# A change to a kernel

A Trainium2 kernel in raw Bass. Each change is traced through the code before it is run; then its result is given, and at the end why.

## The inputs

From the reference program:

~~~python
D_MODEL = 1024
BATCH = 1
SEQ = 256
DEPTH = 2
N_A_LAYERS = DEPTH // 2
N_B_LAYERS = DEPTH - N_A_LAYERS
N_DENSE_LAYERS = (DEPTH + 1) // 2
N_MOE_LAYERS = DEPTH // 2
HGRN_EXPAND = 128
HGRN_HEADS = D_MODEL // HGRN_EXPAND
HGRN_DK = HGRN_EXPAND
HGRN_DV = D_MODEL // HGRN_HEADS
HGRN_CHUNK = 64
SWA_HEAD_DIM = 64
SWA_Q_HEADS = D_MODEL // SWA_HEAD_DIM
SWA_KV_HEADS = 4
SWA_GROUP = SWA_Q_HEADS // SWA_KV_HEADS
WINDOW = 128
REL_BUCKETS = 32
REL_MAX_DIST = 128
D_FF_DENSE = 2816
N_EXPERTS = 8
TOP_K = 2
D_FF_EXPERT = 3584
MOE_BLOCK = 256
NORM_EPS = 1e-6
kernel_name = 'hybrid_hgrn2_swa_yoco_moe'
_drawn_inputs = setup_inputs
def setup_inputs(seed: int = 0) -> dict:
    key = jax.random.key(seed)
    ks = jax.random.split(key, 24)
    D = D_MODEL
    f32 = jnp.float32
    def w(k, shape, fan_in):
        return jax.random.normal(k, shape, f32) * (fan_in ** -0.5)
    def gain(k, shape):
        return 1.0 + 0.05 * jax.random.normal(k, shape, f32)
    q_width = SWA_Q_HEADS * SWA_HEAD_DIM
    kv_width = 2 * SWA_KV_HEADS * SWA_HEAD_DIM
    return {
        'x': jax.random.normal(ks[0], (BATCH, SEQ, D), f32),
        'hgrn_w_in': w(ks[1], (N_A_LAYERS, D, 4 * D), D),
        'hgrn_lb': 0.1 * jax.random.normal(ks[2], (DEPTH + 1, D), f32),
        'hgrn_gnorm': gain(ks[3], (N_A_LAYERS, HGRN_DV)),
        'hgrn_w_out': w(ks[4], (N_A_LAYERS, D, D), D),
        'swa_w_q': w(ks[5], (N_B_LAYERS, D, q_width), D),
        'swa_q_gain': gain(ks[6], (N_B_LAYERS, SWA_HEAD_DIM)),
        'swa_sink': jax.random.normal(ks[7], (N_B_LAYERS, SWA_Q_HEADS), f32),
        'swa_w_o': w(ks[8], (N_B_LAYERS, q_width, D), q_width),
        'kv_norm': gain(ks[9], (D,)),
        'kv_w': w(ks[10], (D, kv_width), D),
        'k_gain': gain(ks[11], (SWA_HEAD_DIM,)),
        'rel_bias': 0.5 * jax.random.normal(ks[12], (REL_BUCKETS, SWA_Q_HEADS), f32),
        'attn_norm': gain(ks[13], (DEPTH, D)),
        'ffn_norm': gain(ks[14], (DEPTH, D)),
        'ffn_w_gate': w(ks[15], (N_DENSE_LAYERS, D, D_FF_DENSE), D),
        'ffn_w_up': w(ks[16], (N_DENSE_LAYERS, D, D_FF_DENSE), D),
        'ffn_w_down': w(ks[17], (N_DENSE_LAYERS, D_FF_DENSE, D), D_FF_DENSE),
        'moe_router': w(ks[18], (N_MOE_LAYERS, D, N_EXPERTS), D),
        'moe_w_gate': w(ks[19], (N_MOE_LAYERS, N_EXPERTS, D, D_FF_EXPERT), D),
        'moe_w_up': w(ks[20], (N_MOE_LAYERS, N_EXPERTS, D, D_FF_EXPERT), D),
        'moe_w_down': w(ks[21], (N_MOE_LAYERS, N_EXPERTS, D_FF_EXPERT, D), D_FF_EXPERT),
    }
def setup_inputs(seed=0):
    import zlib
    import numpy as np
    out = dict(_drawn_inputs(seed))
    spreads = {}
    factors = {}
    for name, (base, spread) in spreads.items():
        noise = np.random.default_rng([zlib.crc32(name.encode()), seed]).standard_normal(out[name].shape)
        drawn = base * np.exp(spread * noise) if base else spread * noise
        out[name] = jnp.asarray(drawn.astype(out[name].dtype))
    for name, factor in factors.items():
        out[name] = (out[name] * factor).astype(out[name].dtype)
    return out
~~~

## The kernel

This version passes the check below. Parts that the changes do not touch are left out, as marked.

~~~python
import math
from contextlib import ExitStack
import numpy as np
import concourse.bass as bass
from concourse import mybir
P = 128
D = 1024
KT = D // P
T = 256
TT = T // P
HEADS, HD = 8, 128
CH = 64
NCH = T // CH
QH, KVH, AD = 16, 4, 64
# ... lines 15 to 17 left out
FF = 2816
# ... lines 19 to 23 left out
CW = 2048
RAW, SPLIT = 6, 3
LEAD = 2
N_IN, N_OUT, N_FF, N_DOWN, N_K, N_Q, N_V, N_O = 16, 4, 2 * FF // 256, FF // 256, 1, 4, 1, 4
C_OUT = N_IN
C_FF = C_OUT + N_OUT
C_DOWN = C_FF + N_FF
C_KV = C_DOWN + N_DOWN
C_Q = C_KV + N_K
C_V = C_Q + N_Q
C_O = C_V + N_V
C_MOE = C_O + N_O
CAP, GRPS, GTOK = 96, 3, 32
SUPERS = ((0, 512), (2048, 384))
N_UP, N_DN = 4 * KT, FE // 256
UP_RING, DN_RING = RAW + 2, 7
# ... lines 40 to 67 left out
def build_program(nc, a, out):
# ... lines 69 to 78 left out
    for part in (1, 0, 2, 3):
# ... lines 80 to 85 left out
    for half in range(2):
# ... lines 87 to 90 left out
    def up_source(e, i):
        sup, half, kt = i // (2 * KT), i // KT % 2, i % KT
        at, n = SUPERS[sup]
# ... lines 94 to 102 left out
    with ctx:
        def sb(stack, name, shape, dt=f32):
            return stack.enter_context(nc.sbuf_tensor(name, shape, dt))
# ... lines 106 to 111 left out
        ht_hi = sb(ctx, "ht_hi", [P, KT, T], f32r)
        ht_lo = sb(ctx, "ht_lo", [P, KT, T], f32r)
# ... lines 114 to 141 left out
        w_hi = sb(dense, "w_hi", [P, SPLIT, CW], f32r)
        w_lo = sb(dense, "w_lo", [P, SPLIT, CW], f32r)
        s = ExitStack()
        fT = sb(s, "fT", [P, HEADS, T])
        qT = sb(s, "qT", [P, HEADS, T])
        gT = sb(s, "gT", [P, HEADS, T])
        eT = sb(s, "eT", [P, HEADS, T])
        q_from = [sb(s, f"q_from{j}", [P, HEADS, NCH - 1 - j, CH]) for j in range(NCH - 1)]
        val = sb(s, "val", [P, TT, D])
        og = sb(s, "og", [P, TT, D])
# ... lines 152 to 157 left out
        mid_hi = sb(s, "mid_hi", [P, FF // P, T], f32r)
        mid_lo = sb(s, "mid_lo", [P, FF // P, T], f32r)
# ... lines 160 to 162 left out
        s = ExitStack()
        bias_rev = sb(s, "bias_rev", [P, QH, 2 * P])
        vt = sb(s, "vt", [P, TT, 256])
        kT = sb(s, "kT", [P, KVH, T])
        aqT = sb(s, "aqT", [P, QH // 2, T])
# ... lines 168 to 173 stand in the diff
        pairs = ExitStack()
# ... lines 175 to 181 stand in the diff
        mx = sb(s, "mx", [P, KVH, TT, GRP])
        negm = sb(s, "negm", [P, KVH, TT, GRP])
        sinkd = sb(s, "sinkd", [P, KVH, TT, GRP])
        rsum = sb(s, "rsum", [P, KVH, TT, GRP])
        s.close()
# ... lines 187 to 189 left out
        xT = sb(ctx, "xT", [P, GRPS, KT, GTOK])
        sel = sb(ctx, "sel", [P, TT, CAP])
        xr = sb(ctx, "xr", [P, GRPS, D // 4])
# ... lines 193 to 197 left out
        yb = sb(ctx, "yb", [CAP, D])
# ... lines 199 to 201 left out
        end_selT = sb(ctx, "end_selT", [CAP, T])
# ... lines 203 to 205 left out
        hidT = [sb(s, f"hidT{i}", [P, GRPS, n // GTOK, GTOK]) for i, (at, n) in enumerate(SUPERS)]
        s.close()
        hnT = sb(ctx, "hnT", [P, KT, T])
# ... lines 209 to 226 left out
        banks = [ctx.enter_context(nc.psum_tensor(f"bank{i}", [P, 512], f32)) for i in range(8)]
# ... lines 228 to 230 left out
        split_ready = sem("split_ready")
        chunk_used = sem("chunk_used")
# ... lines 233 to 253 left out
        h_part = sem("h_part")
        part_done = sem("part_done")
        fresh_turned = sem("fresh_turned")
        fresh_hi = sem("fresh_hi")
        fresh_lo = sem("fresh_lo")
# ... lines 259 to 290 left out
        mid_split = sem("mid_split")
# ... lines 292 to 340 left out
        def split_view(buf, c, width):
            return buf[:, c % SPLIT, :].rearrange("p (k c) -> p k c", c=width)
        def up_slot(i):
            k = i % UP_RING
            return raw[:, (C_MOE + k) % RAW, :] if k < RAW else up_more[:, k - RAW, :]
        LOGIT_BANKS = ([banks[2], banks[3], banks[0]], [banks[4], banks[5], banks[1]])
        PAIR_BANKS = [banks[0], banks[1], banks[4], banks[5]]
        HGRN_OUT = [[banks[2], banks[3]], [banks[0], banks[1]]]
# ... lines 349 to 354 stand in the diff
        END_BANKS = [banks[1], banks[2], banks[5], banks[0]]
        TURN0 = TURN_ATT
        H_MOE = 8
        RAW_TURN = {(0, 0): banks[1], (0, 1): banks[5], (1, 0): banks[6], (1, 1): banks[7]}
# ... lines 359 to 367 left out
        def _(sp):
            for t in range(TT):
                sp.dma_start(h[:, t, :], a["x"][0][P * t:P * t + P, :]).then_inc(x_loaded[t], 16)
            loads = [
                (const[:, K_HOT:K_END], a["shape_constants"][:, K_HOT:K_END]),
                (rel[:, :], a["rel_bias"]),
                (gain_row[:, :], a["ffn_norm"][1:2, :].to_broadcast([P, D])),
# ... lines 375 to 379 left out
            for c, src in enumerate(stream):
# ... lines 381 to 385 left out
                if c >= RAW:
                    sp.wait_ge(split_ready, c - RAW + 1)
                dst = raw[:, c % RAW, :].rearrange("p (k c) -> p k c", k=src.shape[1])
                if c == 0:
                    sp.dma_start(dst[:, 0:4, :], src[:, 0:4, :]).then_inc(first_full, 16)
                    sp.dma_start(dst[:, 4:8, :], src[:, 4:8, :]).then_inc(raw_full[0], 16)
                else:
                    sp.dma_start(dst, src).then_inc(raw_full[c % RAW], 16)
# ... lines 394 to 399 left out
            def load_down(e, i, used):
# ... lines 401 to 403 left out
                dst = dn[:, i % DN_RING, :].rearrange("p (k c) -> p k c", k=2)
                sp.dma_start(dst, down_source(e, i)).then_inc(dn_full[i % DN_RING], 16)
            for i in range(RAW):
                sp.wait_ge(split_ready, C_MOE - RAW + i + 1)
                load_up(0, i, None)
            sp.wait_ge(chunk_used, C_MOE)
            sp.wait_ge(h_part, 3 * 4)
# ... lines 411 to 435 left out
            for t in range(TT):
                for half in range(2):
                    cut = slice(512 * half, 512 * half + 512)
                    sp.wait_ge(combined, 2 * t + half + 1)
                    sp.dma_start(out[0][P * t:P * t + P, cut], h[:, t, cut]).then_inc(stored, 16)
            sp.wait_ge(stored, 16 * TT * 2)
        @block.gpsimd
        def _(pool):
# ... lines 444 to 464 left out
            for t in range(TT):
                if t == 1:
                    for half in range(2):
                        pool.wait_ge(h_part, H_MOE + 2 + half + 1)
                        cut = slice(512 * half, 512 * half + 512)
                        by_block = lambda row: row.rearrange("p (m c i) -> p m c i", c=4, i=GTOK)
                        nc.gpsimd.tensor_tensor(xs[:, 1, :].rearrange("p (c m i) -> p m c i", c=4, i=GTOK)[:, 4 * half:4 * half + 4],
                                                by_block(h[:, 1, cut]), by_block(gain_row[:, cut]), MUL).then_inc(gained, 1)
# ... lines 473 to 476 left out
            pool.wait_ge(chunk_used, C_MOE)
# ... lines 478 to 493 left out
            for t in range(TT):
                for i in range(2):
                    at = bass.IndirectOffsetOnAxis(ap=early_slot[:, t, i:i + 1], axis=0)
                    nc.gpsimd.indirect_dma_start(out=early[:, t, i, :], out_offset=None, in_=slot_rows, in_offset=at).then_inc(fetched[t][i], 16)
# ... lines 498 to 506 left out
        def _(act):
# ... lines 508 to 514 left out
            def round_chunk(c, slot_raw, raw_count, slot):
                act.wait_ge(raw_full[slot_raw], raw_count)
                if not (isinstance(c, int) and c < SPLIT):
                    act.wait_ge(chunk_used, c - (SPLIT - 1))
                nc.scalar.activation(w_hi[:, slot, :], raw[:, slot_raw, :], ACT.Copy).then_inc(hi_ready, 1)
            def round_to(c_last):
                while nxt[0] <= c_last:
                    c = nxt[0]
                    round_chunk(c, c % RAW, 16 * (c // RAW + 1), c % SPLIT)
                    nxt[0] += 1
# ... lines 525 to 539 stand in the diff
                                               scale=cols[:, gain_at + kt:gain_at + kt + 1])
                ins.then_inc(fresh_hi, 1)
            def turn_split(hi, u):
                act.wait_ge(turned, ta[0] + 1)
                bank = turn[ta[0] % 2]
                nc.scalar.activation(hi[:, 2 * u:2 * u + 2, :], bank[:, :].rearrange("p (k t) -> p k t", k=2),
# ... lines 546 to 549 left out
            for dst, src in ((vecs[0:16, :], a["ffn_norm"].rearrange("l (r c) -> (l r) c", c=P)),
                             (vecs[16:24, :], a["kv_norm"].rearrange("(r c) -> r c", c=P)),
                             (vecs[24:48, :], a["hgrn_lb"].rearrange("l (r c) -> (l r) c", c=P))):
                act.dma_start(dst, src).then_inc(vecs_loaded, 16)
# ... lines 554 to 557 left out
            norm_stats(0, [0])
            def round_x(pairs):
                for u in pairs:
                    act.wait_ge(fresh_turned, u + 1)
                    for k in range(2):
                        kt = 2 * u + k
                        ins = nc.scalar.activation(ht_hi[:, kt, :], FRESH_1[u][:, T * k:T * k + T], ACT.Copy,
                                                   scale=cols[:, kt:kt + 1])
                    ins.then_inc(fresh_hi, 1)
            half_chunk = lambda buf, part: buf[:, 0, 1024 * part:1024 * part + 1024]
# ... lines 568 to 570 left out
            nc.scalar.activation(half_chunk(w_hi, 0), half_chunk(raw, 0), ACT.Copy).then_inc(first_hi, 1)
            round_x((2, 3))
            act.wait_ge(raw_full[0], 16)
            nc.scalar.activation(half_chunk(w_hi, 1), half_chunk(raw, 1), ACT.Copy).then_inc(hi_ready, 1)
# ... lines 575 to 582 left out
            for c in range(N_IN):
                round_to(c + LEAD)
                if c >= 8:
                    act.wait_ge(chunk_used, c + 1)
# ... lines 587 to 591 left out
                bank = proj_bank(c)
                part, i = divmod(c, 4)
# ... lines 594 to 597 left out
                elif part >= 2:
                    dst = val if part == 2 else og
# ... lines 600 to 609 left out
                if c == 10:
                    act.wait_ge(q_scaled, 1)
                    nc.scalar.activation(flatT(eT), flatT(gT), ACT.Exp, scale=-1.0).then_inc(expk_ready, 1)
# ... lines 613 to 615 left out
            act.dma_start(slot_rows.rearrange("(n p) d -> p n d", p=P),
                          a["shape_constants"][:, K_ZERO:K_ZERO + D].unsqueeze(1).to_broadcast([P, blocks, D])).then_inc(rows_zeroed, 16)
# ... lines 618 to 627 left out
            round_to(C_OUT + 2)
            pair_squares(2)
            head_roots(8, 4, HD, 3)
            turn_split(ht_hi, 0)
            turn_split(ht_hi, 1)
            pair_squares(3)
            head_roots(12, 4, HD, 4)
# ... lines 635 to 644 stand in the diff
                round_to(g + LEAD)
                act.wait_ge(gate_scaled, b + 1)
                nc.scalar.activation(ff_silu[:, b % 2, :], ff_silu[:, b % 2, :], ACT.Silu).then_inc(silu_ready, 1)
                round_to(g + 1 + LEAD)
                act.wait_ge(hid_ready, b + 1)
                nc.scalar.activation(mid_hi[:, 2 * b:2 * b + 2, :], ff_hid[:, b % 2, :].rearrange("p (k t) -> p k t", k=2),
                                     ACT.Copy).then_inc(mid_rounded, 1)
            round_to(C_KV)
            norm_stats(2, [0])
            for group in GROUPS:
                fresh_round(kv_hi, 32, 8, group)
            round_to(C_Q)
            for j, group in enumerate(GROUPS):
                act.wait_ge(fresh_lo, LO_KV + j + 1)
                fresh_round(ht_hi, 8, 8, group)
            norm_stats(2, [1])
# ... lines 661 to 665 left out
            act.wait_ge(chunk_used, C_KV + 1)
            act.wait_ge(rstd_ready, 3)
            for t in range(TT):
                mine = tok_rstd[:, 2, t:t + 1]
                keys = banks[0][:, 256 * t:256 * t + 256]
                nc.scalar.activation(kk[:, t, :], keys, ACT.Copy, scale=mine).then_inc(kv_out, 1)
                nc.scalar.activation(ksq[:, t, :], keys, ACT.Square, scale=mine).then_inc(kv_out, 1)
# ... lines 673 to 675 left out
            def query_roots(half):
                for t in range(TT):
                    if t == 0:
                        act.wait_ge(tile_done, half + 1)
                    else:
                        act.wait_ge(chunk_used, C_Q + 2 * half + 2)
                    nc.scalar.activation(xs[:, t, 512 * half:512 * half + 512], banks[2 + 2 * half + t][:, :],
                                         ACT.Square, scale=tok_rstd[:, 2, t:t + 1]).then_inc(sq_ready, 1)
# ... lines 684 to 695 left out
            for g in range(KVH):
# ... lines 697 to 709 left out
                if g == 0:
                    act.wait_ge(chunk_used, C_V + 1)
                    for t in range(TT):
                        nc.scalar.activation(vt[:, t, :], banks[1][:, 256 * t:256 * t + 256], ACT.Copy,
                                             scale=tok_rstd[:, 2, t:t + 1]).then_inc(kv_out, 1)
# ... lines 715 to 720 left out
            def rows_copy(group):
                t, half = group
                act.wait_ge(raw_turned, 2 * t + half + 1)
                nc.scalar.activation(hnT[:, 4 * half:4 * half + 4, P * t:P * t + P],
                                     RAW_TURN[group][:, :].rearrange("p (k t) -> p k t", k=4), ACT.Copy).then_inc(rows_turned_act, 1)
# ... lines 726 to 732 left out
            nc.scalar.activation(xs[:, 1, :], xs[:, 1, :], ACT.Copy, scale=tok_rstd[:, 3, 1:2]).then_inc(hn_ready[1], 1)
# ... lines 734 to 739 left out
            with act.Fori(0, n_items) as n:
                for sup, (_, w) in enumerate(SUPERS):
                    act.wait_ge(up_used, n * N_UP + (2 * sup + 1) * KT)
# ... lines 743 to 756 left out
        def _(dve):
# ... lines 758 to 764 left out
            def rest_chunk(c, slot_raw, slot):
                dve.wait_ge(hi_ready, c + 1)
                nc.vector.tensor_tensor(w_lo[:, slot, :], raw[:, slot_raw, :], plain(w_hi[:, slot, :]), SUB).then_inc(split_ready, 1)
            def rest_to(c_last):
                while nxt[0] <= c_last:
# ... lines 770 to 778 stand in the diff
                        out=lo[:, kt, P * t:P * t + P], in0=FRESH_2[group][:, P * k:P * k + P],
                        scalar=cols[:, gain_at + kt:gain_at + kt + 1], in1=plain(hi[:, kt, P * t:P * t + P]), op0=MUL, op1=SUB)
                ins.then_inc(fresh_lo, 1)
            def copy_row(i):
                dve.wait_ge(row_full, i + 1)
                nc.vector.tensor_copy(rstd_row[:, :], banks[5][:, 0:T]).then_inc(row_ready, 1)
            def turn_rest(hi, lo, u):
                dve.wait_ge(turn_hi, rounded[0] + 1)
                bank = turn[td[0] % 2]
                nc.vector.tensor_tensor(lo[:, 2 * u:2 * u + 2, :], bank[:, :].rearrange("p (k t) -> p k t", k=2),
                                        plain(hi[:, 2 * u:2 * u + 2, :]), SUB).then_inc(turn_free, 1)
                td[0] += 1
                rounded[0] += 1
            def turn_copy(dst, part=None):
                dve.wait_ge(turned, td[0] + 1)
                src = turn[td[0] % 2][:, :] if part is None else turn[td[0] % 2][:, 0:part]
                if len(dst.shape) == 3:
# ... lines 796 to 807 stand in the diff
                else:
                    nc.vector.scalar_tensor_tensor(out=part, in0=bank[:, :], scalar=scale, in1=part, op0=MUL, op1=ADD).then_inc(h_part, 1)
            rounded = [0]
            nc.vector.memset(eT[:, 0, 0:P], 0.0).then_inc(blank_ready, 1)
# ... lines 812 to 814 left out
            def rest_x(pairs):
                for u in pairs:
                    dve.wait_ge(fresh_hi, u + 1)
                    for k in range(2):
                        kt = 2 * u + k
                        ins = nc.vector.scalar_tensor_tensor(
                            out=ht_lo[:, kt, :], in0=FRESH_1[u][:, T * k:T * k + T], scalar=cols[:, kt:kt + 1],
                            in1=plain(ht_hi[:, kt, :]), op0=MUL, op1=SUB)
                    ins.then_inc(fresh_lo, 1)
            half_chunk = lambda buf, part: buf[:, 0, 1024 * part:1024 * part + 1024]
            rest_x((0, 1))
            dve.wait_ge(first_hi, 1)
            nc.vector.tensor_tensor(half_chunk(w_lo, 0), half_chunk(raw, 0), plain(half_chunk(w_hi, 0)), SUB).then_inc(first_lo, 1)
            rest_x((2, 3))
            dve.wait_ge(hi_ready, 1)
            nc.vector.tensor_tensor(half_chunk(w_lo, 1), half_chunk(raw, 1), plain(half_chunk(w_hi, 1)), SUB).then_inc(split_ready, 1)
# ... lines 831 to 855 left out
            def scale_features(c):
                dst = fT if c < 4 else qT
                i = c % 4
                dve.wait_ge(chunk_used, c + 1)
                nc.vector.tensor_tensor(dst[:, 2 * i:2 * i + 2, :], proj_bank(c)[:, :].rearrange("p (k t) -> p k t", k=2),
                                        rstd_row[:, :].unsqueeze(1).to_broadcast([P, 2, T]), MUL).then_inc(feat_free, 1)
# ... lines 862 to 937 left out
            def pair_rows(u):
                dve.wait_ge(root_ready, u + 1)
                part = rstd[:, 4 * u:4 * u + 4]
                then(nc.vector.reciprocal(part, part))
                if u == 0:
                    dve.wait_ge(og_ready, TT)
                for hd in (2 * u, 2 * u + 1):
                    for t in range(TT):
                        n = 2 * t + hd % 2
                        ins = nc.vector.scalar_tensor_tensor(
                            out=y[:, D * t + HD * hd:D * t + HD * hd + HD], in0=PAIR_BANKS[u][:, HD * n:HD * n + HD],
# ... lines 949 to 959 left out
            turn_rest(ht_hi, ht_lo, 0)
            pair_rows(2)
            turn_rest(ht_hi, ht_lo, 1)
            pair_sums(3)
            pair_rows(3)
# ... lines 965 to 979 stand in the diff
                g = C_FF + 2 * b
                rest_to(g + LEAD)
                if b == 4:
                    dve.wait_ge(router_loaded, 16)
                    nc.vector.tensor_tensor(router[:, :, :], router[:, :, :], cols[:, 24:32].unsqueeze(2).to_broadcast([P, KT, E]),
# ... lines 985 to 990 left out
                dve.wait_ge(chunk_used, g + 1)
                nc.vector.tensor_tensor(ff_silu[:, b % 2, :].rearrange("p (k t) -> p k t", k=2),
                                        banks[2 * (b % 2)][:, :].rearrange("p (k t) -> p k t", k=2),
                                        rstd_row[:, :].unsqueeze(1).to_broadcast([P, 2, T]), MUL).then_inc(gate_scaled, 1)
                rest_to(g + 1 + LEAD)
                if b >= 1:
                    dve.wait_ge(mid_rounded, b)
                    nc.vector.tensor_tensor(mid_lo[:, 2 * b - 2:2 * b, :], ff_hid[:, (b - 1) % 2, :].rearrange("p (k t) -> p k t", k=2),
                                            plain(mid_hi[:, 2 * b - 2:2 * b, :]), SUB).then_inc(mid_split, 1)
                dve.wait_ge(silu_ready, b + 1)
                dve.wait_ge(chunk_used, g + 2)
                nc.vector.tensor_tensor(ff_hid[:, b % 2, :], ff_silu[:, b % 2, :], banks[2 * (b % 2) + 1][:, :],
                                        MUL).then_inc(hid_ready, 1)
            b = FF // 256
            dve.wait_ge(mid_rounded, b)
            nc.vector.tensor_tensor(mid_lo[:, 2 * b - 2:2 * b, :], ff_hid[:, (b - 1) % 2, :].rearrange("p (k t) -> p k t", k=2),
                                    plain(mid_hi[:, 2 * b - 2:2 * b, :]), SUB).then_inc(mid_split, 1)
            rest_to(C_KV)
            down_to = [[banks[4], banks[5]], [banks[2], banks[3]]]
            add = lambda t, half: add_part(C_KV - 1, 3, (t, half), down_to[t][half], tok_rstd[:, 1, t:t + 1])
# ... lines 1011 to 1020 stand in the diff
            for group in GROUPS:
                fresh_rest(ht_hi, ht_lo, 8, LO_Q, group)
            rest_to(C_Q + 1)
            dve.wait_ge(kv_out, 2 * TT)
# ... lines 1025 to 1034 left out
            def query_sums(half):
                for t in range(TT):
                    dve.wait_ge(sq_ready, 4 + TT * half + t + 1)
                    at = QH * half + 8 * t
                    nc.vector.tensor_reduce(ssq[:, at:at + 8], heads(xs[:, t, 512 * half:512 * half + 512]), AX.X, ADD).then_inc(ssq_ready, 1)
            def query_norms(half):
# ... lines 1041 to 1043 left out
                for t in range(TT):
                    at = QH * half + 8 * t
                    part = rstd[:, at:at + 8]
                    then(nc.vector.tensor_scalar(part, part, tok_rstd[:, 2, t:t + 1], None, MUL))
                    nc.vector.tensor_tensor(heads(xs[:, t, 512 * half:512 * half + 512]), heads(banks[2 + 2 * half + t][:, :]),
                                            part.unsqueeze(2).to_broadcast([P, 8, AD]), MUL).then_inc(q_normed, 1)
# ... lines 1050 to 1078 left out
            def att_rest(g):
                dve.wait_ge(turn_hi, rounded[0] + 1)
                nc.vector.tensor_tensor(ht_lo[:, 2 * g:2 * g + 2, :], turn[td[0] % 2][:, :].rearrange("p (k t) -> p k t", k=2),
                                        plain(ht_hi[:, 2 * g:2 * g + 2, :]), SUB).then_inc(turn_free, 1)
# ... lines 1083 to 1103 left out
            add = lambda t, half: add_part(C_MOE - 1, 6, (t, half), OUT_BANKS[t][half], None)
# ... lines 1105 to 1120 left out
            nc.vector.tensor_copy(hnT[:, 4:8, P:T], RAW_TURN[1, 1][:, :].rearrange("p (k t) -> p k t", k=4)).then_inc(rows_turned_dve, 1)
# ... lines 1122 to 1199 left out
            with dve.Fori(0, n_items) as n:
                for sup, (_, w) in enumerate(SUPERS):
                    dve.wait_ge(up_used, n * N_UP + (2 * sup + 2) * KT)
# ... lines 1203 to 1217 left out
            nc.vector.tensor_copy(end_selT[:, :], banks[0][0:CAP, 0:T]).then_inc(end_sel_ready, 1)
            dve.wait_ge(early_added, 2 * TT)
            for t in range(TT):
                for half in range(2):
                    part = h[:, t, 512 * half:512 * half + 512]
                    dve.wait_ge(end_full, 2 * t + half + 1)
                    nc.vector.tensor_tensor(part, part, END_BANKS[2 * t + half][:, :], ADD).then_inc(combined, 1)
        @block.tensor
        def _(pe):
            tp = [0]
            ident = const[:, K_ID:K_ID + P]
            def product(dst, st, mv, first, last):
                nc.tensor.matmul(dst, st[0], mv[0], start=first, stop=False)
                nc.tensor.matmul(dst, st[0], mv[1], start=False, stop=False)
                return nc.tensor.matmul(dst, st[1], mv[0], start=False, stop=last)
            def turn_bank():
                if tp[0] >= 2:
                    pe.wait_ge(turn_free, tp[0] - 1)
                bank = turn[tp[0] % 2]
                tp[0] += 1
                return bank
            def turn_rows(rows, quarters=range(4)):
                for u in quarters:
                    bank = turn_bank()
                    for k in range(2):
                        for t in range(TT):
                            kt = 2 * u + k
# ... lines 1245 to 1252 stand in the diff
                    ins = nc.tensor.transpose(bank[:, P * k:P * k + P], h[:, t, P * kt:P * kt + P], ident)
                ins.then_inc(fresh_turned, 1)
            def spread_row(i):
                pe.wait_ge(rstd_ready, i + 1)
                for t in range(TT):
# ... lines 1258 to 1260 left out
            def split_since(since, kt):
                if since is not None and kt % 2 == 0:
                    pe.wait_ge(turn_free, since + kt // 2 + 1)
            def to_features(c, bank, hi, lo, fresh=None):
                pe.wait_ge(split_ready, c + 1)
                wh, wl = split_view(w_hi, c, 256), split_view(w_lo, c, 256)
                for half in range(2):
                    for k in range(KT):
                        if half == 0 and fresh is not None and k in fresh:
                            pe.wait_ge(fresh_lo, fresh[k])
                        cut = slice(P * half, P * half + P)
# ... lines 1272 to 1278 stand in the diff
                    for q in range(max(1, width // 512)):
                        w = min(width, 512)
                        for k in range(kts):
                            kt = k0 + k
                            if t == q == 0:
                                split_since(since, kt)
                            if fresh is not None and q == 0 and (t, k) in fresh:
                                pe.wait_ge(fresh_lo, fresh[t, k])
                            tok = slice(P * t, P * t + P)
# ... lines 1288 to 1304 stand in the diff
            pe.wait_ge(ident_loaded, 16)
            pe.wait_ge(gain_loaded, 16)
            nc.tensor.transpose(turn_bank()[:, 0:16], bias_row[:, 0:P], const[0:16, K_ID:K_ID + 16]).then_inc(turned, 1)
            for t in range(TT):
                pe.wait_ge(x_loaded[t], 16)
                for kt in range(KT):
                    u, k = divmod(kt, 2)
                    ins = nc.tensor.transpose(FRESH_1[u][:, T * k + P * t:T * k + P * t + P], h[:, t, P * kt:P * kt + P], ident)
                    if t == 1 and k == 1:
                        ins.then_inc(fresh_turned, 1)
# ... lines 1315 to 1318 left out
            def first_features(bank):
                wh, wl = split_view(w_hi, 0, 256), split_view(w_lo, 0, 256)
                for part in range(2):
                    if part:
                        pe.wait_ge(split_ready, 1)
                    else:
                        pe.wait_ge(first_lo, 1)
                    for half in range(2):
                        cut, dst = slice(P * half, P * half + P), bank[:, 256 * half:256 * half + 256]
                        for k in range(4 * part, 4 * part + 4):
                            if half == 0 and k % 2 == 0:
                                pe.wait_ge(fresh_lo, k // 2 + 1)
                            nc.tensor.matmul(dst, wh[:, k, cut], ht_hi[:, k, :], start=k == half == 0, stop=False, skip_group_check=True)
                            nc.tensor.matmul(dst, wh[:, k, cut], ht_lo[:, k, :], start=False, stop=False, skip_group_check=True)
                            ins = nc.tensor.matmul(dst, wl[:, k, cut], ht_hi[:, k, :], start=False, stop=k == KT - 1, skip_group_check=True)
                ins.then_inc(chunk_used, 1)
            def project(c):
# ... lines 1336 to 1341 left out
                bank = proj_bank(c)
# ... lines 1343 to 1357 left out
            def scores(hd):
                bank = turn_bank()
# ... lines 1360 to 1370 left out
                whole(CH, P, P, key(3), qT[:, hd, P:T]).then_inc(turned, 1)
            def readout(hd):
                pe.wait_ge(turn_free, score_use[hd])
                at = HD * (hd % 2)
                d0 = PAIR_BANKS[hd // 2][:, at:at + HD]
                d1 = PAIR_BANKS[hd // 2][:, 2 * HD + at:2 * HD + at + HD]
# ... lines 1377 to 1393 left out
                readout(hd)
                scores(hd + 2)
            since = tp[0]
            def turn_pair(u):
# ... lines 1398 to 1405 stand in the diff
            readout(7)
            turn_pair(1)
# ... lines 1408 to 1428 stand in the diff
                nc.tensor.matmul(LOGIT_BANKS[g % 2][b][:, :], const[:, K_ANTI:K_ANTI + P],
                                 bias_rev[:, GRP * g:GRP * g + GRP, :][:, heads, 2 * P - P * (t + 1):2 * P],
                                 start=True, stop=False)
            two_tiles = lambda bank: lambda t, q: bank[:, 256 * t:256 * t + 256]
            def queries(i):
                half, part = divmod(i, 2)
                to_rows(C_Q + i, 512, 4, 4 * part, KT, ht_hi, ht_lo, lambda t, q: banks[2 + 2 * half + t][:, :], None, "tile",
                        fresh={(t, 0): LO_Q + 2 * t + part + 1 for t in range(TT)} if half == 0 else None)
            queries_turned = []
            def turn_queries(half):
                for t in range(TT):
                    pe.wait_ge(q_normed, TT * half + t + 1)
                    bank = turn_bank()
                    for k in range(4):
# ... lines 1443 to 1449 stand in the diff
            pe.wait_ge(keys_ready, 2)
            for t in range(TT):
                bank = turn_bank()
                for g in range(KVH):
                    ins = nc.tensor.transpose(bank[:, P * g:P * g + P], k2[:, t, g, :, :].rearrange("p i e -> p (i e)"), ident)
# ... lines 1455 to 1457 left out
            def logits(g):
# ... lines 1459 to 1466 left out
                def one_head(t, hh, told, by):
                    head, seen = GRP * g + hh, P * (t + 1)
                    rows = slice(AD * (hh % 2), AD * (hh % 2) + AD)
                    bank, at = (0, P * hh) if t == 0 else (1 + hh % 2, 2 * P * (hh // 2))
                    ins = nc.tensor.matmul(LOGIT_BANKS[g % 2][bank][:, at:at + seen], aqT[rows, head // 2, P * t:P * t + P],
                                           kT[rows, g, 0:seen], start=False, stop=told)
                    if by is not None:
# ... lines 1474 to 1483 left out
            def turn_probs(g):
                for u in range(3):
                    bank = turn_bank()
# ... lines 1487 to 1491 left out
            def attend(g, turned_by):
                pT = pTs[g % 2]
                pe.wait_ge(turn_free, turned_by)
                bank = turn_bank()
                for hh in range(GRP):
                    row, at = AD * (hh % 2), 256 * (hh // 2)
# ... lines 1498 to 1524 left out
            def finish_out(t, q):
                tok, cut = slice(P * t, P * t + P), slice(512 * q, 512 * q + 512)
                for i in (2, 3):
                    if t == q == 0:
                        pe.wait_ge(turn_free, attended[i])
                        pe.wait_ge(split_ready, C_O + i + 1)
                    wh, wl = split_view(w_hi, C_O + i, D), split_view(w_lo, C_O + i, D)
                    for k in range(2):
                        kt = 2 * i + k
                        ins = product(OUT_BANKS[t][q][:, :], (ht_hi[:, kt, tok], ht_lo[:, kt, tok]), (wh[:, k, cut], wl[:, k, cut]),
                                      False, kt == KT - 1)
                    if (t, q) == (1, 1):
                        ins.then_inc(chunk_used, 1)
                if (t, q) != (1, 1):
                    ins.then_inc(part_done, 1)
            def turn_raw(t, half):
                pe.wait_ge(h_part, H_MOE + 2 * t + half + 1)
                for k in range(4):
                    kt = 4 * half + k
# ... lines 1544 to 1588 left out
            def up_products(out_banks, i, w):
                kt = i % KT
# ... lines 1591 to 1596 left out
            def down_products(i):
                for half in range(2):
                    q = 2 * i + half
                    sup, m = (0, q) if q < 16 else (1, q - 16)
                    for j in range(GRPS):
                        for c in range(4):
                            d, g = (j, c) if c < GRPS else (GRPS, j)
                            ins = nc.tensor.matmul(banks[6 + j // 2][GTOK * c:GTOK * c + GTOK, 256 * (j % 2):256 * (j % 2) + 256],
# ... lines 1605 to 1607 left out
                                                   skip_group_check=True)
# ... lines 1609 to 1612 left out
            with nc.Fori(0, n_items, engines=bass.OrderedEngineSet([pe.engine]), hint_back_edge=True,
                         head_slot={pe.engine: LOOP_SLOT}) as n:
                pe.wait_ge(x_ready, n + GRPS)
                for i in range(N_UP):
                    sup, phase, kt = i // (2 * KT), i // KT, i % KT
# ... lines 1618 to 1656 left out
~~~

## The check

Each version is built for the chip and then run in the instruction-level simulator with its race detector on. The run must end, and the outputs must be finite and agree with the reference within bounds. A version can fail by a data race, a semaphore race, a deadlock, NaN or inf, wrong values, a read of memory that it has not written, or a refusal by the build. The simulator fills memory that was never written with NaN and refuses most reads of bytes that still belong to an earlier tile. The race detector takes semaphore waits and drains, with what follows from them, as order. Queue order serves between TensorE's matmuls and transposes, except in the row-tile case below; on another engine it does not order a compute instruction's write after an earlier compute instruction's read, whatever the distance. It also counts as data races, when nothing orders them, two engines on one PSUM bank and 32-partition quadrant, reads included; two matmuls from different row tiles of one tiling mode into one bank and quadrant; and two Pool instructions in which different Q7 cores both read or both write the same 16 partitions, the cores being counted from each operand's start partition. A wait on an engine's compute instruction covers its earlier compute instructions. Most reads of SBUF or PSUM bytes last written under another tensor's name are refused, padding included.

## Change 1, to the kernel above

~~~diff
--- before.py
+++ after.py
@@ -168,6 +168,7 @@
         prs = [sb(s, "pr0", [P, 12, P])]
         pTs = [sb(s, "pT0", [P, 12, P])]
         kvs = ExitStack()
+        past_mid = sb(kvs, "past_mid", [P, 512])
         kv_hi = sb(kvs, "kv_hi", [P, KT, T], f32r)
         kv_lo = sb(kvs, "kv_lo", [P, KT, T], f32r)
         kvs.close()
@@ -175,7 +176,7 @@
         prs.append(sb(pairs, "pr1", [P, 12, P]))
         pTs.append(sb(pairs, "pT1", [P, 12, P]))
         pairs.close()
-        over_kv = sb(s, "over_kv", [P, 2 * KT * T])
+        over_kv = sb(s, "over_kv", [P, 512 + 2 * KT * T])
         kk = pTs[0][:, 0:4, :].rearrange("p (t k) c -> p t (k c)", t=TT)
         ksq = prs[0][:, 0:4, :].rearrange("p (t k) c -> p t (k c)", t=TT)
         k2 = prs[0][:, 4:12, :].rearrange("p (t g) (i e) -> p t g i e", t=TT, i=2)
@@ -349,6 +350,7 @@
         OUT_BANKS = [[banks[2], banks[3]], [banks[0], banks[4]]]
         TURN_ATT = 3 + HEADS + 4 + TT + 4 + 4 * KVH
         GROUPS = ((0, 0), (0, 1), (1, 0), (1, 1))
+        BY_HALF = ((0, 0), (1, 0), (0, 1), (1, 1))
         FRESH_1 = [banks[4], banks[5], banks[2], banks[3]]
         FRESH_2 = {(0, 0): banks[6], (0, 1): banks[7], (1, 0): banks[4], (1, 1): banks[5]}
         LO_FFN, LO_KV, LO_Q = 4, 8, 12
@@ -525,15 +527,15 @@
             def head_roots(at, n, width, count):
                 act.wait_ge(ssq_ready, count)
                 nc.scalar.activation(rstd[:, at:at + n], ssq[:, at:at + n], ACT.Sqrt, bias=eps[:, :], scale=1.0 / width).then_inc(root_ready, 1)
-            def norm_stats(i, tiles=range(TT)):
+            def norm_stats(i, tiles=range(TT), order=GROUPS):
                 for t in tiles:
                     if i:
-                        act.wait_ge(h_part, 4 * (i - 1) + 2 * t + 2)
+                        act.wait_ge(h_part, 4 * (i - 1) + order.index((t, 1)) + 1)
                     spare = hidT[0][:, 0:2, :, :].rearrange("p g m t -> p (g m t)") if i == 3 else xs[:, t, :]
                     nc.scalar.activation(spare, h[:, t, :], ACT.Square, accum_out=tok_sum[:, i, t:t + 1]).then_inc(stats_ready, 1)
-            def fresh_round(hi, gain_at, turned_at, group):
+            def fresh_round(hi, gain_at, turned_at, group, order=GROUPS):
                 t, half = group
-                act.wait_ge(fresh_turned, turned_at + 2 * t + half + 1)
+                act.wait_ge(fresh_turned, turned_at + order.index(group) + 1)
                 for k in range(4):
                     kt = 4 * half + k
                     ins = nc.scalar.activation(hi[:, kt, P * t:P * t + P], FRESH_2[group][:, P * k:P * k + P], ACT.Copy,
@@ -635,10 +637,12 @@
             turn_split(ht_hi, 2)
             turn_split(ht_hi, 3)
             round_to(C_FF)
-            norm_stats(1, [0])
-            for group in GROUPS:
-                fresh_round(ht_hi, 16, 4, group)
-            norm_stats(1, [1])
+            fresh_round(ht_hi, 16, 4, (0, 0), BY_HALF)
+            fresh_round(ht_hi, 16, 4, (1, 0), BY_HALF)
+            norm_stats(1, [0], BY_HALF)
+            fresh_round(ht_hi, 16, 4, (0, 1), BY_HALF)
+            fresh_round(ht_hi, 16, 4, (1, 1), BY_HALF)
+            norm_stats(1, [1], BY_HALF)
             round_to(C_FF + 1)
             for b in range(FF // 256):
                 g = C_FF + 2 * b
@@ -770,9 +774,9 @@
                     c = nxt[0]
                     rest_chunk(c, c % RAW, c % SPLIT)
                     nxt[0] += 1
-            def fresh_rest(hi, lo, gain_at, lo_at, group):
+            def fresh_rest(hi, lo, gain_at, lo_at, group, order=GROUPS):
                 t, half = group
-                dve.wait_ge(fresh_hi, lo_at + 2 * t + half + 1)
+                dve.wait_ge(fresh_hi, lo_at + order.index(group) + 1)
                 for k in range(4):
                     kt = 4 * half + k
                     ins = nc.vector.scalar_tensor_tensor(
@@ -796,12 +800,12 @@
                     src = src.rearrange("p (a b) -> p a b", a=dst.shape[1])
                 nc.vector.tensor_copy(dst, src).then_inc(turn_free, 1)
                 td[0] += 1
-            def add_part(c, done, group, bank, scale):
+            def add_part(c, done, group, bank, scale, order=GROUPS):
                 t, half = group
                 if group == (1, 1):
                     dve.wait_ge(chunk_used, c + 1)
                 else:
-                    dve.wait_ge(part_done, done + 2 * t + half + 1)
+                    dve.wait_ge(part_done, done + order.index(group) + 1)
                 part = h[:, t, 512 * half:512 * half + 512]
                 if scale is None:
                     nc.vector.tensor_tensor(part, part, bank[:, :], ADD).then_inc(h_part, 1)
@@ -965,15 +969,15 @@
             turn_rest(ht_hi, ht_lo, 2)
             turn_rest(ht_hi, ht_lo, 3)
             rest_to(C_FF)
-            add = lambda t, half: add_part(C_FF - 1, 0, (t, half), HGRN_OUT[t][half], None)
-            rest = lambda t, half: fresh_rest(ht_hi, ht_lo, 16, LO_FFN, (t, half))
+            add = lambda t, half: add_part(C_FF - 1, 0, (t, half), HGRN_OUT[t][half], None, BY_HALF)
+            rest = lambda t, half: fresh_rest(ht_hi, ht_lo, 16, LO_FFN, (t, half), BY_HALF)
             add(0, 0)
-            add(0, 1)
             add(1, 0)
             rest(0, 0)
+            add(0, 1)
+            rest(1, 0)
             add(1, 1)
             rest(0, 1)
-            rest(1, 0)
             rest(1, 1)
             rest_to(C_FF + 1)
             for b in range(FF // 256):
@@ -1011,10 +1015,10 @@
             rest = lambda t, half: fresh_rest(kv_hi, kv_lo, 32, LO_KV, (t, half))
             add(0, 0)
             add(0, 1)
+            rest(0, 0)
             add(1, 0)
-            rest(0, 0)
+            rest(0, 1)
             add(1, 1)
-            rest(0, 1)
             rest(1, 0)
             rest(1, 1)
             rest_to(C_Q)
@@ -1245,8 +1249,8 @@
                             ins = nc.tensor.transpose(bank[:, 256 * k + P * t:256 * k + P * t + P],
                                                       rows(t)[:, P * kt:P * kt + P], ident)
                     ins.then_inc(turned, 1)
-            def turn_fresh(t, half, at):
-                pe.wait_ge(h_part, at + 2 * t + half + 1)
+            def turn_fresh(t, half, at, order=GROUPS):
+                pe.wait_ge(h_part, at + order.index((t, half)) + 1)
                 bank = FRESH_2[(t, half)]
                 for k in range(4):
                     kt = 4 * half + k
@@ -1272,7 +1276,7 @@
                         ins = product(bank[:, 256 * half:256 * half + 256], (wh[:, k, cut], wl[:, k, cut]),
                                       (hi[:, k, :], lo[:, k, :]), k == 0, k == KT - 1)
                 ins.then_inc(chunk_used, 1)
-            def to_rows(c, width, kts, k0, n_k, hi, lo, dst, since=None, tell=False, fresh=None, then_turn=None):
+            def to_rows(c, width, kts, k0, n_k, hi, lo, dst, since=None, tell=False, fresh=None, between=None):
                 pe.wait_ge(split_ready, c + 1)
                 wh, wl = split_view(w_hi, c, width), split_view(w_lo, c, width)
                 for t in range(TT):
@@ -1288,17 +1292,28 @@
                             cut = slice(w * q, w * q + w)
                             ins = product(dst(t, q), (hi[:, kt, tok], lo[:, kt, tok]), (wh[:, k, cut], wl[:, k, cut]),
                                           kt == 0, kt == n_k - 1)
-                        if k0 + kts == n_k and tell == "parts" and (t, q) != (1, 1):
-                            ins.then_inc(part_done, 1)
-                        if then_turn is not None and (t, q) == (1, 0):
-                            turn_fresh(0, 0, then_turn)
-                            turn_fresh(0, 1, then_turn)
                     if t == 0 and tell == "tile" and k0 + kts == n_k:
                         ins.then_inc(tile_done, 1)
+                    if t == 0 and between is not None:
+                        turn_fresh(*between)
                 ins.then_inc(chunk_used, 1)
-                if then_turn is not None:
-                    turn_fresh(1, 0, then_turn)
-                    turn_fresh(1, 1, then_turn)
+            def finish_part(c, k0, n_k, hi, lo, bank, t, q, since=None, between=None):
+                tok, cut = slice(P * t, P * t + P), slice(512 * q, 512 * q + 512)
+                for i in range(2):
+                    if t == q == 0:
+                        pe.wait_ge(split_ready, c + i + 1)
+                    wh, wl = split_view(w_hi, c + i, D), split_view(w_lo, c + i, D)
+                    for k in range(2):
+                        kt = k0 + 2 * i + k
+                        if t == q == 0:
+                            split_since(since, kt)
+                        ins = product(bank[:, :], (hi[:, kt, tok], lo[:, kt, tok]), (wh[:, k, cut], wl[:, k, cut]), False, kt == n_k - 1)
+                    if (t, q) == (1, 1):
+                        ins.then_inc(chunk_used, 1)
+                    if i == 0 and between is not None:
+                        turn_fresh(*between)
+                if (t, q) != (1, 1):
+                    ins.then_inc(part_done, 1)
             pe.wait_ge(blank_ready, 1)
             for _ in range(10):
                 nc.tensor.matmul(banks[0][:, 0:P], eT[:, 0, 0:P], eT[:, 0, 0:P], start=True, stop=True)
@@ -1398,8 +1413,9 @@
                 pe.wait_ge(y_ready, u + 1)
                 turn_rows(lambda t: gT[:, :, :].rearrange("p h t -> p (h t)")[:, D * t:D * t + D], [u])
             def project_hgrn(i):
-                to_rows(C_OUT + i, D, 2, 2 * i, KT, ht_hi, ht_lo, lambda t, q: HGRN_OUT[t][q][:, :], since, "parts",
-                        then_turn=0 if i == N_OUT - 1 else None)
+                to_rows(C_OUT + i, D, 2, 2 * i, KT, ht_hi, ht_lo, lambda t, q: HGRN_OUT[t][q][:, :], since)
+            def finish_hgrn(t, q, between=None):
+                finish_part(C_OUT + 2, 4, KT, ht_hi, ht_lo, HGRN_OUT[t][q], t, q, since, between)
             pe.wait_ge(proj_free, 8)
             readout(6)
             turn_pair(0)
@@ -1408,21 +1424,50 @@
             project_hgrn(0)
             turn_pair(2)
             turn_pair(3)
-            for i in range(1, N_OUT):
-                project_hgrn(i)
+            project_hgrn(1)
+            finish_hgrn(0, 0)
+            finish_hgrn(1, 0)
+            turn_fresh(0, 0, 0, BY_HALF)
+            finish_hgrn(0, 1)
+            turn_fresh(1, 0, 0, BY_HALF)
+            finish_hgrn(1, 1, (0, 1, 0, BY_HALF))
+            def gate_features(bank):
+                pe.wait_ge(split_ready, C_FF + 1)
+                wh, wl = split_view(w_hi, C_FF, 256), split_view(w_lo, C_FF, 256)
+                for part in range(2):
+                    for half in range(2):
+                        cut, dst = slice(P * half, P * half + P), bank[:, 256 * half:256 * half + 256]
+                        if half == 0:
+                            pe.wait_ge(fresh_lo, LO_FFN + 2 * part + 2)
+                        for k in range(4 * part, 4 * part + 4):
+                            nc.tensor.matmul(dst, wh[:, k, cut], ht_hi[:, k, :], start=k == half == 0, stop=False, skip_group_check=True)
+                            nc.tensor.matmul(dst, wh[:, k, cut], ht_lo[:, k, :], start=False, stop=False, skip_group_check=True)
+                            ins = nc.tensor.matmul(dst, wl[:, k, cut], ht_hi[:, k, :], start=False, stop=k == KT - 1, skip_group_check=True)
+                        if part == half == 0:
+                            turn_fresh(1, 1, 0, BY_HALF)
+                ins.then_inc(chunk_used, 1)
             for b in range(FF // 256):
                 if b >= 2:
                     pe.wait_ge(hid_ready, b - 1)
                 for i in range(2):
-                    to_features(C_FF + 2 * b + i, banks[2 * (b % 2) + i], ht_hi, ht_lo,
-                                {0: LO_FFN + 3, 4: LO_FFN + 4} if b + i == 0 else None)
                     if b + i == 0:
+                        gate_features(banks[0])
                         spread_row(1)
+                    else:
+                        to_features(C_FF + 2 * b + i, banks[2 * (b % 2) + i], ht_hi, ht_lo)
             down_bank = [[banks[4], banks[5]], [banks[2], banks[3]]]
-            for i in range(N_DOWN):
+            for i in range(N_DOWN - 2):
                 pe.wait_ge(mid_split, i + 1)
-                to_rows(C_DOWN + i, D, 2, 2 * i, FF // P, mid_hi, mid_lo, lambda t, q: down_bank[t][q][:, :], None, "parts",
-                        then_turn=4 if i == N_DOWN - 1 else None)
+                to_rows(C_DOWN + i, D, 2, 2 * i, FF // P, mid_hi, mid_lo, lambda t, q: down_bank[t][q][:, :])
+            pe.wait_ge(mid_split, N_DOWN)
+            def finish_down(t, q, between=None):
+                finish_part(C_DOWN + N_DOWN - 2, 2 * N_DOWN - 4, FF // P, mid_hi, mid_lo, down_bank[t][q], t, q, None, between)
+            finish_down(0, 0)
+            finish_down(0, 1)
+            turn_fresh(0, 0, 4)
+            finish_down(1, 0)
+            turn_fresh(0, 1, 4)
+            finish_down(1, 1, (1, 0, 4))
             logit_banks = ((0, slice(0, GRP)), (1, slice(0, GRP, 2)), (1, slice(1, GRP, 2)))
             def biases(g, b):
                 t, heads = logit_banks[b]
@@ -1443,7 +1488,7 @@
                         ins = nc.tensor.transpose(bank[:, P * k:P * k + P], xs[:, t, P * (4 * half + k):P * (4 * half + k) + P], ident)
                     ins.then_inc(turned, 1)
                 queries_turned.append(tp[0])
-            to_rows(C_KV, 256, KT, 0, KT, kv_hi, kv_lo, two_tiles(banks[0]),
+            to_rows(C_KV, 256, KT, 0, KT, kv_hi, kv_lo, two_tiles(banks[0]), between=(1, 1, 4),
                     fresh={(t, 4 * half): LO_KV + 2 * t + half + 1 for t, half in GROUPS})
             for i in range(N_Q - 1):
                 queries(i)
~~~

### Trace

1. Hunks in order.
   - `past_mid` (512 fp32, 2048 bytes) goes in front of `kv_hi`/`kv_lo`; `over_kv` grows by the same amount.
   - `BY_HALF` is added.
   - ACT: `norm_stats` and `fresh_round` take an order. The FFN rounds go (0,0), (1,0), stats 0, (0,1), (1,1), stats 1.
   - DVE: `fresh_rest` and `add_part` take an order. The FFN and KV add/rest sequences are rearranged.
   - PE: `turn_fresh` takes an order. `to_rows` loses "parts" telling and `then_turn`, and gains `between`. New `finish_part`, `finish_hgrn`, `gate_features` and `finish_down` touch banks 0-5 and 7, `part_done`, `chunk_used`, `fresh_turned`, `ht_*` and `mid_*`.
   - `to_rows(C_KV)` now turns (1,1) between its tiles.

2. HGRN semaphore counts. PE finishes (0,0), (1,0), (0,1), each with `ins.then_inc(part_done, 1)`, giving 1, 2, 3; (1,1) gives the second of its `chunk_used` increments, reaching C_FF. DVE waits `done + order.index(group) + 1` = 1, 2, 3, then `chunk_used` C_FF. `h_part` therefore counts 1..4 in BY_HALF order. The turns wait 1 for (0,0), 2 for (1,0), 3 for (0,1), 4 for (1,1). `norm_stats(1,[0])` needs both halves of tile 0: index of (0,1) is 2, so it waits 3; tile 1 waits 4. `fresh_turned` and `fresh_hi` go 5, 6, 7, 8 in the same order. All agree.

3. Can HGRN deadlock? The PE queue is: f00, f10, turn00 (h 1), f01, turn10 (h 2), f11 first chunk, turn01 (h 3), f11 second chunk, gate. DVE: add00, add10, rest00, add01, rest10, add11, rest01, rest11.
   - rest00 needs ACT's first round, hence turn00, which needs only h 1.
   - add01 needs f01, queued after turn00, which is satisfied.
   - rest10 needs turn10 (h 2).
   - turn01 needs add01, already ahead of rest10.
   - add11 needs `chunk_used` C_FF, after turn01.
   - Gate's first wait, `LO_FFN + 2 * part + 2` = 6, needs rest10, which is before add11. Its turn11 needs h 4, which follows f11. Its second wait is 8, after turn11 and both remaining rests.
   ACT's `norm_stats(1,[0])` waits for h 3 between rounds 6 and 7, which add01 gives without needing round 7. No cycle.

4. Split slots. `finish_hgrn` holds chunks C_OUT+2 and C_OUT+3 together. Rounding c waits `chunk_used` ≥ c−2. For C_FF that is C_OUT+2, met by `project_hgrn(1)`. For C_FF+1 it is C_OUT+3, met inside f11; ACT reaches it only after its fresh rounds. Three slots hold the two open chunks and C_FF. For the down side, C_KV needs C_KV−2 chunks used; PE uses up to C_DOWN+8 in the loop, whose count is exactly C_KV−2. `round_to(C_Q)` needs C_KV−1, which f11's first chunk gives. Closed.

5. `ht_hi` and `ht_lo` are overwritten while HGRN still reads them: is a live block hit?
   - Rounds (0,0) and (1,0) write kt 0..3. Of PE's HGRN output products, only those of `project_hgrn(0)` and `(1)` read these, before turn00 on PE.
   - Round (0,1) writes kt 4..7, tokens 0..127. Its turn stands after f01, and the remaining f11 products read `tok` 128..255.
   - Round (1,1) follows all of f11.
   `fresh_turned` orders ACT behind those reads, and `fresh_hi` orders DVE. A wait on a PE compute instruction, here the transpose that raises `fresh_turned`, covers PE's earlier compute instructions by the check's rule. No overlap.

6. PSUM in that stage.
   - Turns go to banks 6, 4, 7, 5. Banks 6 and 7 may be the turn banks (their definition is left out); f00 at kt 6 waits `turn_free` since+4, so the last `turn_pair` banks are drained before turn00.
   - Banks 4 and 5 are `PAIR_BANKS[2]` and `[3]`. DVE's last reads precede `y_ready`, waited on in `turn_pair(3)`.
   - ACT and DVE both read each fresh bank, but DVE waits on ACT's `fresh_hi`. DVE adds use banks 0..3.
   - Gate writes bank 0, `HGRN_OUT[1][0]`; add10 precedes rest10, covered by the wait for 6.
   - `spread_row(1)` and `copy_row` use bank 5 after gate's wait for 8, so both readers of turn11 are done.
   - C_FF+1 uses bank 1 after add11, also before rest11. Closed.

7. `gate_features` accumulation. `start=k == half == 0` is true only at part 0, half 0, k 0. The Trainium skill's PSUM page says that clears the written-bits of the whole bank over the written quadrants. M is 128, so all four are cleared; half 1's first matmul finds clear bits and overwrites. Part 1 adds k 4..7 on set bits, and the interleaved transpose goes to bank 5, another zero region. In `finish_part` start is False everywhere; `to_rows` with k0 = 0 started each of the four banks once. Values hold.

8. Down stage. The loop covers i 0..8 (kt 0..17); `finish_down` has k0 = 18 and takes kt 18, 19 from C_DOWN+9 and 20, 21 from C_DOWN+10, stopping at 21. `part_done` goes 4, 5, 6 in GROUPS order; DVE waits 4, 5, 6, then `chunk_used` C_KV. `mid_split` 11 is given before DVE's `rest_to(C_KV)`, so the single late wait blocks nothing. PE: f00, f01, turn00 (h 5), f10, turn01 (h 6), f11 first chunk, turn10 (h 7), f11 rest, KV tile 0 (`fresh_lo` 9, 10), turn11 (h 8), tile 1 (11, 12). DVE: add00, add01, rest00, add10, rest01, add11, rest10, rest11. Tile 0 needs rest01 only, which precedes add11; turn11 needs add11 only. ACT's `norm_stats(2,[0])` needs h 6, given before rest00. No cycle.

9. Banks in the down stage: turn10 writes bank 4 (`down_bank[0][0]`) after h 7, so add00 has read it. turn11 writes bank 5 after h 8, after add01. KV writes bank 0; tile 1's start clears bits but not tile 0's finished data.

10. Does `kv_hi` land on `mid_*` still read by f11? Before `kv_hi`, the attention stack holds 16384+2048+4096+8192+6144+6144 = 43008 bytes; `past_mid` brings it to 45056. `mid_hi` and `mid_lo` take 2×22528 = 45056. If the two stacks share a base and `mid_hi` comes first, `kv_hi` starts exactly past `mid_lo`. The stack lines between are left out, so the base is not proved; the sum matches to the byte. Without the gap, (1,0)'s round could hit `mid_lo` kt 20, 21, tile 1, during f11's second chunk. Whatever buffer follows `mid_lo` is not read by the printed PE down products. `ff_hid`'s last reads precede `mid_split` 11, which PE waits on before any of these turns.

11. `over_kv` is 512+4096 floats, 18432 bytes, ending at 61440, where `kv_lo` also ends; `pr1` and `pT1` (12288) still fit inside. The four statistics tensors move up 2048 bytes and end at 61952. The HGRN stack already has 32768+12288+8192+8192 = 61440 before its left-out lines, so growth past the old peak is at most small. The whole total cannot be formed. `past_mid` is never read.

12. Weighing. No count, cycle or overlap fails in the printed lines. The riskiest access is ACT writing `kv_hi` for (1,0) while f11 still reads `mid_lo`; `past_mid = sb(kvs, "past_mid", [P, 512])` closes it on the byte sum, subject to the left-out stack lines. The next is round (0,1) over `ht_hi`, closed by f01 standing before turn01. The forecast is a pass.

Verdict before the run: it passes the check (chance of passing: 85 in 100).

### Result

The version passed the check. It also gave the right result on a Trainium2 chip.

## Why change 1 passed

A near version read memory that it had not written, or went out of bounds:

~~~text
RuntimeError: Attempt to read data for sbuf tensor mid_lo (id: 54) accessed memory that's potentially conflicting with
  - kv_hi (line 105, 
~~~

From that version to this one:

~~~diff
--- before.py
+++ after.py
@@ -169,4 +169,5 @@
         pTs = [sb(s, "pT0", [P, 12, P])]
         kvs = ExitStack()
+        past_mid = sb(kvs, "past_mid", [P, 512])
         kv_hi = sb(kvs, "kv_hi", [P, KT, T], f32r)
         kv_lo = sb(kvs, "kv_lo", [P, KT, T], f32r)
@@ -176,5 +177,5 @@
         pTs.append(sb(pairs, "pT1", [P, 12, P]))
         pairs.close()
-        over_kv = sb(s, "over_kv", [P, 2 * KT * T])
+        over_kv = sb(s, "over_kv", [P, 512 + 2 * KT * T])
         kk = pTs[0][:, 0:4, :].rearrange("p (t k) c -> p t (k c)", t=TT)
         ksq = prs[0][:, 0:4, :].rearrange("p (t k) c -> p t (k c)", t=TT)
~~~

The weakest place is the memory under `kv_hi` while PE still reads `mid_lo`. In `finish_down(1, 1, (1, 0, 4))` the turn of group (1,0) stands between the two chunks, so ACT's `fresh_round` may write `kv_hi` while the second chunk's products, kt 20 and 21, still read `mid_lo`.

The line that keeps this right is `past_mid = sb(kvs, "past_mid", [P, 512])`. The buffers before it take 16384+2048+4096+8192+12288 = 43008 bytes; its 2048 bytes make 45056. `mid_hi` and `mid_lo` take 2×22528 = 45056, so `kv_hi` begins where `mid_lo` ends, if both stacks share a base and `mid_hi` stands first in its own (the lines between them are left out).

The near version lacks that line, and its message names exactly this pair, a read of `mid_lo` against `kv_hi`. By the sum, `kv_hi` kt 0 and 1 then lie on `mid_lo` kt 20 and 21. The read that tripped is likely in the second chunk of `finish_down(1, 1, …)`, where the round of group (1,0) can come before the read; the message gives no instruction.

The second hunk grows `over_kv` to 18432 bytes, so that it still reaches the end of `kv_lo` at 61440 and the statistics tensors start after it.

The deciding rule comes from the check: most reads of SBUF or PSUM bytes last written under another tensor's name are refused.

The trace in hindsight. The forecast was right. Step 10 decided it: it named the pair `mid_lo` and `kv_hi`, the group (1,0), kt 20 and 21, and f11's second chunk, and its sums 43008, 45056 and 2×22528 recount correctly. The near version's message agrees with its statement that without the gap the round could hit `mid_lo`. That step rested on a shared stack base in left-out lines; the message supports an overlap there, and the pass settles that the gap suffices. Step 6 rested on the unprinted turn banks and step 11 on an unformed space total; the result shows that the version builds and runs with no conflict found.

To carry over. When a change lets the next stage's writes begin between the last products of the current stage, add up the byte offsets of buffers that reuse closed stacks, and check that the newly written one starts past every operand still to be read.
